# A change to a kernel

A Trainium2 kernel in raw Bass. Each change is traced through the code before it is run; then its result is given, and at the end why.

## The inputs

From the reference program:

~~~python
D_MODEL = 1024
BATCH = 1
SEQ = 256
DEPTH = 2
HEAD_DIM = 64
HGRN_WIDTH = D_MODEL // 4
HGRN_HEADS = HGRN_WIDTH // HEAD_DIM
HGRN_KEY_DIM = HEAD_DIM
HGRN_VAL_DIM = HEAD_DIM
HGRN_KEY_WIDTH = HGRN_HEADS * HGRN_KEY_DIM
HGRN_CHUNK = 64
ATTN_WIDTH = 3 * D_MODEL // 8
ATTN_HEADS = ATTN_WIDTH // HEAD_DIM
DILATED_PAIRS = ((128, 1), (512, 4), (2048, 16))
ATTN_BLOCK = 128
NUM_BUCKETS = 32
MAX_DISTANCE = 2048
SSM_WIDTH = D_MODEL - HGRN_WIDTH - ATTN_WIDTH
SSM_HEADS = SSM_WIDTH // HEAD_DIM
SSM_GROUPS = 2
SSM_STATE = 128
SSM_CONV = 4
SSM_CHUNK = 64
SSM_CONV_CH = SSM_WIDTH + 2 * SSM_GROUPS * SSM_STATE
MIX_WIDTH = HGRN_WIDTH + ATTN_WIDTH + SSM_WIDTH
IN_SIZES = (HGRN_KEY_WIDTH, HGRN_KEY_WIDTH, HGRN_WIDTH, HGRN_WIDTH, ATTN_WIDTH, ATTN_WIDTH, ATTN_WIDTH, SSM_WIDTH, SSM_CONV_CH, SSM_HEADS)
IN_COLS = 2 * HGRN_KEY_WIDTH + 2 * HGRN_WIDTH + 3 * ATTN_WIDTH + SSM_WIDTH + SSM_CONV_CH + SSM_HEADS
PEER_HEADS = 8
PEER_NKEYS = 128
PEER_DKEY = 128
def setup_inputs(seed=0):
    out = dict(first_inputs(seed))
    for name, value in second_inputs(seed + 1).items():
        if name != "x":
            out[name + "_2"] = value
    return out
def setup_inputs(seed=0):
    import zlib
    import numpy as np
    out = dict(_drawn_inputs(seed))
    spreads = {}
    factors = {'hgrn_norm_w': 5.056,
     'q_norm_w': 8.0,
     'k_norm_w': 8.0,
     'rel_bias': 2.783,
     'ssm_d': 4.402,
     'ffn_norm_w': 8.0,
     'ret_gn_2': 8.0,
     'sg_ln_2': 8.0,
     'norm_xa_2': 8.0,
     'norm_mem_2': 8.0,
     'norm_ffn_2': 3.745,
     'final_norm_2': 2.852}
    for name, (base, spread) in spreads.items():
        noise = np.random.default_rng([zlib.crc32(name.encode()), seed]).standard_normal(out[name].shape)
        drawn = base * np.exp(spread * noise) if base else spread * noise
        out[name] = jnp.asarray(drawn.astype(out[name].dtype))
    for name, factor in factors.items():
        out[name] = (out[name] * factor).astype(out[name].dtype)
    return out
~~~

## The kernel

This version passes the check below. Parts that the changes do not touch are left out, as marked.

~~~python
from collections import defaultdict
from contextlib import ExitStack, contextmanager
import numpy as np
import concourse.bass as bass
from concourse import mybir
ALU = mybir.AluOpType
ACT = mybir.ActivationFunctionType
AX = mybir.AxisListType
F32 = mybir.dt.float32
F32R = mybir.dt.float32r
U32 = mybir.dt.uint32
P = 128
T = 256
D = 1024
TT = T // P
KD = D // P
# ... lines 17 to 21 left out
HG_HEADS, AT_HEADS, SS_HEADS = 4, 6, 6
HG_W, AT_W, SS_W = HG_HEADS * HEAD, AT_HEADS * HEAD, SS_HEADS * HEAD
# ... lines 24 to 26 left out
IN1 = 4 * HG_W + 3 * AT_W + SS_W + CONV_CH + SS_HEADS
# ... lines 28 to 74 left out
def second_chunks():
    def keys(l, pair):
        return [((l, "k", pair, n), "xa_k_2", l, 4 * n, 4, 256 * pair, 256) for n in range(2)]
    def values(l, half):
        return [((l, "v", half, n), "xa_v_2", l, 2 * n, 2, 512 * half, 512) for n in range(4)]
    chunks = []
    for l in range(DEPTH):
# ... lines 82 to 99 left out
        chunks.extend(values(l, 0) if l else [c for pair in range(4) for c in keys(l, pair)])
        for h in range(4):
            columns4(("q", h), "xa_q_2", 256 * h)
        chunks.extend(values(l, 1) if l else values(l, 0) + values(l, 1))
# ... lines 104 to 115 left out
            for n in range(KF // 2):
                rows2(("w", half, n), "w2_2", n, 512 * half)
    return chunks
# ... lines 119 to 125 stand in the diff
AT = {c[0]: g for g, c in enumerate(CHUNKS)}
COLUMNS = {"w_in": IN1, "w_out": D, "peer_w_query": D, "w_in_2": IN2, "w_a_out_2": D, "w_b_out_2": D, "w_c_out_2": D,
           "w_o_2": D, "xa_q_2": D, "xa_k_2": D, "xa_v_2": D, "xa_o_2": D, "w1_2": D_FF, "w3_2": D_FF, "w2_2": D}
ROWS = {"w_a_out_2": 256, "w_b_out_2": 512, "w_c_out_2": 256, "w2_2": D_FF}
HYBRID_PARAMS = {}
for _name, _n in [("attn_norm", KD), ("ffn_norm", KD), ("mix_norm", KD), ("q_norm", 1), ("k_norm", 1),
                  ("conv_w", 4 * CONV_TILES), ("conv_b", CONV_TILES), ("dt_bias", 1), ("a_log", 1), ("d_skip", SS_HEADS)]:
    HYBRID_PARAMS[_name] = (sum(n for _, n in HYBRID_PARAMS.values()), _n)
N_HYBRID = sum(n for _, n in HYBRID_PARAMS.values())
SECOND_PARAMS = {}
for _name, _n in [("norm_mix", KD), ("norm_xa", KD), ("norm_mem", KD), ("norm_ffn", KD), ("ret_gn", 4),
                  ("conv_w", 6), ("sg_b", 4), ("sg_ln", 256), ("sg_w", 512)]:
    SECOND_PARAMS[_name] = (sum(n for _, n in SECOND_PARAMS.values()), _n)
N_SECOND = sum(n for _, n in SECOND_PARAMS.values())
# ... lines 140 to 146 left out
    def __init__(self, before=None):
# ... lines 148 to 153 left out
    def count(self, name=None, stream=None):
        counted = stream or self.own_name
        self.counts[counted] += 1
        if name:
            name = self.named(name)
            assert name not in self.steps.marks, name
            self.steps.marks[name] = (counted, [(loop, base[counted]) for loop, _, base in self.path],
                                      self.counts[counted])
        return self.steps.semaphores[counted], 16 if stream else 1
# ... lines 163 to 209 left out
    def at(self, name, back=0):
        if self.steps.known is None:
            return self.steps.semaphores["dma_start"], 1
        marks = self.steps.known.marks
        if self.named(name) in marks:
            return self.value(*marks[self.named(name)], back)
        last = [f"{name}@hybrid{DEPTH - 1}"]
        return self.value(*marks[next(k for k in (name, *last) if k in marks)], back)
# ... lines 218 to 245 left out
        at = 2 * (T + P) + REL + n * P
# ... lines 247 to 250 left out
        at = h * (T + P)
# ... lines 252 to 254 left out
    at = 4 * (T + P)
# ... lines 256 to 261 left out
def build(nc, dram, out, steps):
    ctx = ExitStack()
    with ctx:
# ... lines 265 to 277 left out
        COMMON = sb("common_sb", [P, N_COMMON])
# ... lines 279 to 327 left out
        PS = ctx.enter_context(nc.psum_tensor("ps", [P, 8, 512], F32))
        IDENT, FLIP = COMMON[:, 0:P], COMMON[:, P:2 * P]
# ... lines 330 to 362 left out
        (MIX, BIAS, DT, DC, CD, HANK, QKT, SUM, RISE, GRAM, CROSS, RESET, DIAGONAL, ROOT), _ = carve(
            mix_at, TT * D, AT_HEADS * (T + P), 6 * T, T, TT * 64, AT_HEADS * T, 6 * T, 2 * T, 2 * T, 4 * T, 2 * T, 2 * T,
            TT * P, T)
        MIX = split(MIX, "p (t d) -> p t d", t=TT)
        DT = split(DT, "p (k t) -> p k t", k=6)
# ... lines 368 to 397 left out
        MEMX, MEM_NEXT = GT[:, 0:TT * D], GT[:, TT * D:2 * TT * D]
        FF_DIAGONAL, FF_ROOT = MT[:, 0:TT * P], MT[:, TT * P:TT * P + T]
        QX, SX, PTX = QKVG[:, 0:KD * T], GT[:, 0:TT * 4 * T], GT[:, TT * 4 * T:2 * TT * 4 * T]
        ABC, RT, R = DM[:, 0:4 * T], SCR_[:, 2 * T:6 * T], QKR
        MEMX, MV, MER = (split(a, "p (t n) -> p t n", t=TT) for a in (MEMX, MV, MER))
        MT, MK, MEM_NEXT, QX = (split(a, "p (k t) -> p k t", k=KD) for a in (MT, MK, MEM_NEXT, QX))
# ... lines 404 to 406 left out
        QKVG, ZG, GT, QKR, R, VN, YC = (split(a, "p (t n) -> p t n", t=TT) for a in (QKVG, ZG, GT, QKR, R, VN, YC))
        DM = split(DM, "p (h s) -> p h s", h=RET_HEADS)
        WSM = split(WSM, "p (g n) -> p g n", g=4)
        SX = split(SX, "p (h t m) -> p h t m", h=4, t=TT)
        PTX = split(PTX, "p (h k t) -> p h k t", h=4, k=TT)
# ... lines 412 to 421 left out
        def weight_block(sp, blocks, tag, l, j):
            name, k0, k, c0, w = blocks[j]
# ... lines 424 to 459 left out
        def front_low(v, *chunks):
            for j, n in chunks:
                v.e.wait_ge(*v.at(f"h{j}c{n}_hi"))
                v.e.tensor_tensor(front_raw(j, n, RAW_LO), front_raw(j, n, RAW), front_hi(j, n).bitcast(F32), ALU.subtract) \
                    .then_inc(*v.count(f"h{j}c{n}_lo"))
        def front_chunk(pe, j, n, tag, x, free=()):
# ... lines 466 to 573 left out
        def product(pe, tag, blocks, j, kind, src, bank, free=(), first=True, last=True):
# ... lines 575 to 617 left out
        def hybrid_pool(p):
            for l in p.layers("hybrid", DEPTH):
# ... lines 620 to 631 left out
                p.e.memset(DT[:, 5, :], 1.0).then_inc(*p.count("dt_clear"))
# ... lines 633 to 647 left out
        def hybrid_scalar(a, l):
# ... lines 649 to 705 left out
            def tokens_out(j):
                _, _, _, c0, w = HYBRID_BLOCKS[j]
                a.e.wait_ge(*a.at(f"h{j}_mm"))
                for t in range(TT):
                    a.e.activation(U[:, t, c0 - 768:c0 - 768 + w], PS[:, 2 * (j % 2) + t, 0:w], ACT.Copy,
                                   scale=STAT[:, 54 + t:55 + t]) \
                        .then_inc(*a.count(f"h{j}_ev" if t else None))
# ... lines 713 to 769 left out
            a.e.activation(DT[0:SS_HEADS, 3, :], DT[0:SS_HEADS, 2, :], ACT.Exp).then_inc(*a.count())
            a.e.activation(STAT[0:SS_HEADS, 56:57], hpar("a_log")[0:SS_HEADS], ACT.Exp).then_inc(*a.count())
            a.e.wait_ge(*a.mine())
            a.e.activation(DT[0:SS_HEADS, 3, :], DT[0:SS_HEADS, 3, :], ACT.Ln, bias=1.0).then_inc(*a.count("dt_log"))
            for n in range(5):
                a.e.wait_ge(*a.at(f"pt{n}"))
                w = min(4, 18 - 4 * n) * P
                a.e.activation(PT.rearrange("p h k t -> p (h k t)")[:, n * 512:n * 512 + w], PS[:, PROB_BANKS[n], 0:w],
                               ACT.Copy).then_inc(*a.count(f"pt{n}_ev"))
# ... lines 779 to 933 left out
        def hybrid_tensor(pe, l):
# ... lines 935 to 955 left out
            def piece(j, n):
                free = [f"h{j - 2}_ev"] + (["pt4_ev"] if j == 7 else [])
                front_chunk(pe, j, n, f"@in{l}", (HT_HI, HT_LO), free if n == 0 else ())
            def head_pairs():
                return [(h, 64 * (h % 2), h // 2) for h in range(HG_HEADS)]
            def gram(name, keys, queries, bank, free):
                pe.e.wait_ge(*pe.at(free))
# ... lines 963 to 968 left out
            def level(span, bank, free):
                pe.e.wait_ge(*pe.at(f"w{span}"))
                w = DECAYED[span].rearrange("p (c t) -> p c t", c=2)
                gram(f"gram{span}", w, w, bank, free)
            def query_turn(half):
                for t in range(TT):
                    pe.e.wait_ge(*pe.at(f"h{8 + half}_x{t}"))
                    for k in range(4):
                        m = pe.e.transpose(PS[:, 4 + 2 * t + half, k * P:(k + 1) * P],
                                           X[:, t, half * 512 + k * P:half * 512 + (k + 1) * P], IDENT)
# ... lines 979 to 1021 left out
            for c in range(6):
                for t in range(TT):
                    m = pe.e.transpose(PS[:, 5 + c // 2, (c % 2) * T + t * P:(c % 2) * T + (t + 1) * P],
                                       QKN[:, t, c * P:(c + 1) * P], IDENT)
# ... lines 1026 to 1047 left out
            for n in range(18):
# ... lines 1049 to 1054 left out
                m = pe.e.transpose(PS[:, PROB_BANKS[n // 4], (n % 4) * P:(n % 4 + 1) * P], src, IDENT)
# ... lines 1056 to 1058 left out
            piece(6, 3)
            pe.e.wait_ge(*pe.at("dc"))
            pe.e.wait_ge(*pe.at("pt4_ev"))
# ... lines 1062 to 1073 stand in the diff
                for c in range(3):
                    m = pe.e.transpose(PS[:, t, c * P:(c + 1) * P], XC[:, c, t * P:(t + 1) * P], IDENT)
            m.then_inc(*pe.count("xs_t"))
# ... lines 1077 to 1112 left out
            for j, n in QUERY_ORDER:
                if (j, n) == (10, 1):
                    query_turn(1)
                if (j, n) == (10, 2):
                    pe.e.wait_ge(*pe.at("n2_diagonal"))
                    pe.e.matmul(PS[:, 4, 0:T], ONES.broadcast_to([P, P]), DIAGONAL, start=True, stop=True) \
# ... lines 1119 to 1167 left out
            for t in range(TT):
                for c in range(3):
                    m = pe.e.transpose(PS[:, t, c * P:(c + 1) * P], HKR[:, t, c, :], IDENT)
# ... lines 1171 to 1258 left out
        def lower_bounds(v):
# ... lines 1260 to 1265 left out
            v.e.tensor_tensor(off, off, LB[:, 0:2].unsqueeze(1).broadcast_to([P, DEPTH, 2]), ALU.mult) \
# ... lines 1267 to 1273 left out
        def hybrid_vector(v, l):
            def bc(ap, n):
                return ap.unsqueeze(2).broadcast_to([P, ap.shape[1], n])
# ... lines 1277 to 1284 left out
            if l:
                front_low(v, (0, 0))
                enter_add(v, l, 0, 0)
                front_low(v, (0, 1))
# ... lines 1289 to 1299 left out
            front_low(v, *([(0, 2)] if l else [(0, 0), (0, 1)]))
            enter_scaled(v, l, weight, 0, 1)
            enter_scaled(v, l, weight, 1, 1)
            if l == 0:
                front_low(v, (0, 2))
# ... lines 1305 to 1307 left out
            front_low(v, (0, 3), (1, 0))
            v.e.wait_ge(*v.at(f"rows@in{l}"))
            v.e.tensor_copy(ROOT, PS[:, 4, 0:T]).then_inc(*v.count(f"root@in{l}"))
            front_low(v, (1, 1))
# ... lines 1312 to 1316 left out
            rows = ROOT.unsqueeze(1).broadcast_to([P, 2, T])
            v.e.wait_ge(*v.at("h0_mm"))
            v.e.wait_ge(*v.mine())
            v.e.tensor_tensor(FS, PS[:, 1, :].rearrange("p (c t) -> p c t", c=2), rows, ALU.mult) \
# ... lines 1321 to 1326 stand in the diff
                v.e.tensor_scalar(FS[:, c, :], FS[:, c, :], STAT[:, 2 + c:3 + c], STAT[:, c:c + 1], ALU.mult,
                                  ALU.add).then_inc(*v.count())
            v.e.wait_ge(*v.mine())
# ... lines 1330 to 1332 left out
            late = FS.rearrange("p c t -> p (c t)").rearrange("p (n i) -> p n i", i=2)
            flat_q, flat_k = (a.rearrange("p c t -> p (c t)") for a in (HQ, KEY))
            v.e.tensor_tensor(w[:, :, 1], flat_q.rearrange("p (n i) -> p n i", i=2)[:, :, 1], late[:, :, 1], ALU.mult) \
# ... lines 1336 to 1342 stand in the diff
            v.e.tensor_tensor_scan(SUM, RESET, LOGF, 0.0, ALU.mult, ALU.add) \
                .then_inc(*v.count("sum"))
            v.e.wait_ge(*v.mine())
            def fall(span, to):
                n = T // span
                b = SUM.rearrange("p (n s) -> p n s", n=n)
                v.e.tensor_tensor(to, b, b[:, :, span - 1:span].broadcast_to([P, n, 2 * span]), ALU.subtract) \
                    .then_inc(*v.count(f"fall{span}"))
            v.e.tensor_tensor(W64.rearrange("p c n s -> p (c n) s"), chunks[0],
# ... lines 1352 to 1358 stand in the diff
            v.e.tensor_tensor(W128[:, :, 1, :], W64[:, :, 1, :], k4[:, :, 1, :], ALU.mult).then_inc(*v.count())
            v.e.tensor_tensor(W128[:, :, 2, :], rise[:, :, 2, :], q4[:, :, 2, :], ALU.mult).then_inc(*v.count())
            v.e.wait_ge(*v.mine())
# ... lines 1362 to 1367 left out
            for n, k in ((0, 1), (3, 2)):
                v.e.tensor_tensor(W128[:, :, n, :], W64[:, :, n, :],
                                  rise[:, :, k, CHUNK - 1:CHUNK].broadcast_to([P, 2, CHUNK]), ALU.mult) \
                    .then_inc(*v.count("w128" if n else None))
            front_low(v, (2, 2))
            for span in SPANS[1:-1]:
                fall(span, DECAYED[span].rearrange("p (n s) -> p n s", s=2 * span))
            front_low(v, (2, 3))
# ... lines 1376 to 1381 left out
            front_low(v, (3, 0), (3, 1))
            grams = GRAM.rearrange("p (n t) -> p n t", t=P)
            v.e.wait_ge(*v.at("merge32"))
            for n, span in enumerate(MASKED + [0]):
                at = 2 * (T + P) + REL + n * P
                mask = PHASE[:, at:at + P] if span else IDENT
# ... lines 1388 to 1391 left out
                v.e.copy_predicated(grams, mask.bitcast(U32).unsqueeze(1).broadcast_to([P, 8, P]),
                                    PS[:, bank:bank + 2, :].rearrange("p i (n t) -> p (i n) t", t=P)) \
                    .then_inc(*v.count(f"merge{span}"))
                front_low(v, FRONT[FRONT.index((3, 2)) + n])
                if l == 0 and n == 1:
                    v.e.wait_ge(*v.at("bias_ev"))
                    v.e.tensor_tensor(BIAS0, BIAS1[:, :, P:T], PHASE[:, T:T + P].unsqueeze(1).broadcast_to([P, AT_HEADS, P]),
                                      ALU.add).then_inc(*v.count())
                if l == 0 and n == 3:
                    v.e.tensor_tensor(BIAS1, BIAS1, PHASE[:, 0:T].unsqueeze(1).broadcast_to([P, AT_HEADS, T]), ALU.add) \
# ... lines 1402 to 1412 left out
            front_low(v, (5, 0))
            o, sq = HEADS, HEADS_SQ
            front_low(v, (5, 1))
# ... lines 1416 to 1429 left out
            front_low(v, (5, 2))
# ... lines 1431 to 1435 left out
            front_low(v, (5, 3))
# ... lines 1437 to 1450 left out
            front_low(v, (6, 0))
# ... lines 1452 to 1458 left out
            front_low(v, (6, 1))
# ... lines 1460 to 1462 left out
            v.e.tensor_tensor(DT[0:SS_HEADS, 0, :], PS[0:SS_HEADS, 3, T:2 * T], ROOT[0:SS_HEADS], ALU.mult).then_inc(*v.count())
# ... lines 1464 to 1467 left out
            z, neg, soft, cum = (DT[0:SS_HEADS, k, :] for k in (1, 2, 3, 4))
            v.e.tensor_scalar(z, DT[0:SS_HEADS, 0, :], hpar("dt_bias")[0:SS_HEADS], None, ALU.add) \
# ... lines 1470 to 1472 left out
            front_low(v, (6, 2))
            conv(1, LATE)
            front_low(v, (6, 3))
# ... lines 1476 to 1479 left out
            v.e.tensor_scalar(soft, neg, STAT[0:SS_HEADS, 56:57], -1.0, ALU.mult, ALU.mult).then_inc(*v.count())
            v.e.wait_ge(*v.mine())
            v.e.tensor_tensor_scan(cum, DT[0:SS_HEADS, 5, :], soft, 0.0, ALU.mult, ALU.add).then_inc(*v.count())
            v.e.wait_ge(*v.mine())
            v.e.tensor_copy(DC[0:SS_HEADS, :], cum).then_inc(*v.count())
            v.e.tensor_copy(DC[32:32 + SS_HEADS, :], neg).then_inc(*v.count("dc"))
            conv(3, LATE, "conv")
            v.e.wait_ge(*v.at("at_exp5"))
            v.e.reciprocal(STAT[:, 32:44], STAT[:, 12:24]).then_inc(*v.count())
            v.e.wait_ge(*v.at("cd_t"))
# ... lines 1490 to 1499 stand in the diff
                                         ALU.subtract, ALU.add) \
                    .then_inc(*v.count(f"dec{h // 3}" if h % 3 == 2 else None))
            v.e.wait_ge(*v.at("xs_t"))
            for t in range(TT):
                x = PS[:, t, 0:SS_W].rearrange("p (h d) -> p h d", d=HEAD)
                v.e.tensor_tensor(XDT[:, t, :].rearrange("p (h d) -> p h d", d=HEAD), x,
                                  bc(CD[:, t, 32:32 + SS_HEADS], HEAD), ALU.mult).then_inc(*v.count())
                v.e.tensor_tensor(XSK[:, t, :].rearrange("p (h d) -> p h d", d=HEAD), x,
                                  bc(hpar("d_skip"), HEAD), ALU.mult).then_inc(*v.count("xdt" if t else None))
            for g in (1, 0):
# ... lines 1510 to 1512 left out
                v.e.tensor_tensor(d, d, PS[:, 4 + 3 * g, 0:T + P].unsqueeze(1).broadcast_to([P, 3, T + P]),
                                  ALU.mult).then_inc(*v.count(f"dec_bc{g}"))
            front_low(v, (8, 0))
# ... lines 1516 to 1548 left out
            front_low(v, (8, 1))
# ... lines 1550 to 1558 left out
            front_low(v, (9, 0), (9, 1))
# ... lines 1560 to 1563 left out
            front_low(v, (8, 2), (8, 3), (9, 2), (9, 3))
# ... lines 1565 to 1571 left out
            front_low(v, (10, 0))
# ... lines 1573 to 1577 left out
            front_low(v, (10, 1))
            scaled_piece(v, "n2", (4, 6), norm, 0, 1)
            scaled_piece(v, "n2", (4, 6), norm, 1, 1)
            front_low(v, (11, 0))
# ... lines 1582 to 1584 left out
            for t in range(TT):
                v.e.tensor_scalar(DIAGONAL[:, t * P:(t + 1) * P], IDENT, STAT[:, 54 + t:55 + t], None, ALU.mult) \
                    .then_inc(*v.count("n2_diagonal" if t else None))
            front_low(v, (11, 1), (10, 2), (10, 3))
            v.e.wait_ge(*v.at("n2_rows"))
            v.e.tensor_copy(ROOT, PS[:, 4, 0:T]).then_inc(*v.count())
            front_low(v, (11, 2), (11, 3))
            v.e.wait_ge(*v.mine())
            v.e.tensor_tensor(HT[:, :, :], HT[:, :, :], ROOT.unsqueeze(1).broadcast_to([P, KD, T]), ALU.mult).then_inc(*v.count("ht"))
            for j in (10, 11):
                v.e.wait_ge(*v.at(f"h{j}_mm"))
                for b in range(2):
                    h = 4 * (j - 10) + 2 * b
                    v.e.tensor_tensor(PQ[:, h:h + 2, :], PS[:, 2 * (j % 2) + b, :].rearrange("p (h t) -> p h t", h=2), rows,
                                      ALU.mult).then_inc(*v.count(f"h{j}_ev" if b else None))
# ... lines 1600 to 1606 left out
            def hot(n):
                at = n * GROUP
                numbers = IOTA.unsqueeze(1).broadcast_to([P, GROUP, P])
# ... lines 1610 to 1695 left out
        def add_to_x(v, tag, blocks, js):
            for j in js:
                c0 = blocks[j][3]
                v.e.wait_ge(*v.at(f"{tag}{j}_mm"))
                for t in range(TT):
                    x = X[:, t, c0:c0 + 512]
                    v.e.tensor_tensor(x, PS[:, 2 * (j % 2) + t, :], x, ALU.add) \
                        .then_inc(*v.count(f"{tag}{j}_ev" if t else None))
        def top_keys(v, t):
            S = SC[:, t, :, :]
            v.e.wait_ge(*v.at(f"key_ev{t}"))
            def best(scores, spare, values, index, n):
                v.e.wait_ge(*v.mine())
                v.e.tensor_copy(LB[:, 14:15], COMMON[:, 0:1]).then_inc(*v.count())
                for c in range(n):
                    v.e.max(values(c)[:, 0:8], scores(c)).then_inc(*v.count())
                v.e.wait_ge(*v.mine())
                v.e.tensor_copy(LB[:, 14:15], COMMON[:, 0:1]).then_inc(*v.count())
                for c in range(n):
                    v.e.max_index(index(c)[:, 0:8], values(c)[:, 0:8], scores(c)).then_inc(*v.count())
                for c in range(n):
                    v.e.match_replace(spare(c), values(c)[:, 0:8], scores(c), -BIG).then_inc(*v.count())
                v.e.wait_ge(*v.mine())
                v.e.tensor_copy(LB[:, 14:15], COMMON[:, 0:1]).then_inc(*v.count())
                for c in range(n):
                    v.e.max(values(c)[:, 8:16], spare(c)).then_inc(*v.count())
                v.e.wait_ge(*v.mine())
                v.e.tensor_copy(LB[:, 14:15], COMMON[:, 0:1]).then_inc(*v.count())
                for c in range(n):
                    v.e.max_index(index(c)[:, 8:16], values(c)[:, 8:16], spare(c)).then_inc(*v.count())
# ... lines 1726 to 1773 left out
            for c in range(2):
                v.e.copy_predicated(
# ... lines 1776 to 1778 left out
                    topf[:, :, c, 1::2].unsqueeze(2).broadcast_to([P, PEER_HEADS, TOPK, TOPK // 2])).then_inc(*v.count())
# ... lines 1780 to 1820 left out
        def load_chunk(sp, g):
            _, src, l, k0, k, c0, w = CHUNKS[g]
# ... lines 1823 to 1838 left out
        def wide(ap):
            return ap.rearrange("p k t -> p (k t)")
        def norm_squares(a, tag, ready, only=None, to=SCR):
# ... lines 1842 to 1881 left out
        def norm_turn(pe, tag, banks, free=()):
# ... lines 1883 to 1890 left out
        def raw_turn(pe, tag, added, half, banks, free=()):
# ... lines 1892 to 1910 left out
        def low_piece(v, tag, t, half, to=HT_LO):
            o = (slice(None), slice(4 * half, 4 * half + 4), slice(t * P, (t + 1) * P))
            v.e.wait_ge(*v.at(f"{tag}_h{t}{half}"))
            v.e.tensor_tensor(to[o], HT[o], HT_HI[o].bitcast(F32), ALU.subtract) \
                .then_inc(*v.count(f"{tag}_l{t}{half}"))
# ... lines 1916 to 1924 left out
        def add_half(v, name, bank, half, last, first=None, rooted=False):
# ... lines 1926 to 1945 left out
        def second_pool(p):
# ... lines 1947 to 1963 left out
            p.e.dma_start(mem_next, wide(MEM_NEXT)).then_inc(*p.count("mem_next_out", "dma_spill"))
            after("mem_next_out")
            after(done(0, "v", 1, 3))
            p.e.dma_start(wide(MT), mem_next).then_inc(*p.count("mem_next_in", "dma_spill"))
# ... lines 1968 to 1972 left out
        def second_scalar(a):
            state = {"g": 0}
            def upto(*key):
                end = min(AT[key] + 3, len(CHUNKS) - 1)
                while state["g"] <= end:
                    split_scalar(a, state["g"])
                    state["g"] += 1
            def out_of_bank(to, bank, name, func=ACT.Copy, scale=1.0):
                a.e.activation(to, PS[:, bank, :], func, scale=scale).then_inc(*a.count(name))
            def keys_out(l, pair):
                upto(l, "k", pair, 1)
                a.e.wait_ge(*a.at(done(l, "k", pair, 1)))
                out_of_bank(wide(MK[:, 2 * pair:2 * pair + 2, :]), KEY_BANKS[l][pair], f"k{l}{pair}_ev")
            def values_out(l, half):
                upto(l, "v", half, 3)
                a.e.wait_ge(*a.at(done(l, "v", half, 3)))
                for t in range(TT):
                    out_of_bank(MV[:, t, half * 512:(half + 1) * 512], VALUE_BANKS[half] + t,
                                f"v{l}{half}_ev" if t else None)
            def mem_high(l, ready):
                for t, half in PIECES:
# ... lines 1994 to 1996 left out
            for l in range(DEPTH):
# ... lines 1998 to 2018 left out
                if l:
                    a.e.wait_ge(*a.at(done(l, "s", 0, 1)))
                    out_of_bank(wide(ABC[:, 0:2, :]), 0, f"ax{l}_ev")
# ... lines 2022 to 2027 left out
                if l:
                    a.e.wait_ge(*a.at(done(l, "s", 2, 1)))
                    out_of_bank(wide(ABC[:, 2:4, :]), 2, f"ab{l}_ev")
# ... lines 2031 to 2033 left out
                for j in MIXED:
# ... lines 2035 to 2065 left out
                    for t in range(TT):
                        out_of_bank(to[:, t, c0:c0 + 512], 2 * (j % 2) + t, f"s{l}{j}_ev" if t else None, func,
                                    1.0 if l else STAT[:, 54 + t:55 + t])
                for half in range(2):
                    upto(l, *(("b", 1, 1), ("o", 1, 0))[half])
                    for t in range(TT):
                        a.e.wait_ge(*a.at(f"mg{l}_t{t}{half}"))
                        a.e.activation(HT_HI[:, 4 * half:4 * half + 4, t * P:(t + 1) * P],
                                       PS[:, MERGE_BANKS[half] + t, :].rearrange("p (k n) -> p k n", k=4), ACT.Copy) \
                            .then_inc(*a.count(f"mg{l}_h{t}{half}"))
                upto(l, "o", 1, 2)
                norm_squares(a, f"nq{l}", added(f"o{l}"), 0)
                norm_high(a, f"nq{l}", PIECES[:2])
                upto(l, "o", 1, 3)
                norm_squares(a, f"nq{l}", added(f"o{l}"), 1)
                upto(l, "v" if l else "k", 0, 0)
                norm_high(a, f"nq{l}", PIECES[2:])
                norm_root(a, f"nq{l}")
# ... lines 2084 to 2089 left out
                    keys_out(0, 3)
                else:
                    values_out(1, 0)
# ... lines 2093 to 2099 stand in the diff
                        c = 2 * h + t
                        a.e.activation(SX[:, h, t, :], PS[:, 4 + h, t * T:(t + 1) * T], ACT.Exp,
                                       bias=STAT[:, 8 + c:9 + c], scale=STAT[:, 56 + t:57 + t], accum_out=STAT[:, 16 + c:17 + c]) \
                            .then_inc(*a.count(f"xe{l}{h}" if t else None))
                def probs_out(h, *key):
                    upto(l, *key)
                    a.e.wait_ge(*a.at(f"ptx{l}{h}"))
                    out_of_bank(PTX[:, h, :, :].rearrange("p k t -> p (k t)"), 2 + h % 2, f"ptx{l}{h}_ev")
                def heads_high(h, *key):
                    upto(l, *key)
                    a.e.wait_ge(*a.at(f"xo{l}{h}"))
                    out_of_bank(wide(HT_HI[:, 2 * h:2 * h + 2, :]), 4 + h, f"xo{l}{h}_h")
# ... lines 2112 to 2142 left out
                else:
                    upto(l, "x", 1, 1)
                    norm_squares(a, f"nf{l}", added(f"x{l}"), 0)
                    norm_high(a, f"nf{l}", PIECES[:2])
                    upto(l, "x", 1, 3)
                    norm_squares(a, f"nf{l}", added(f"x{l}"), 1)
                    norm_high(a, f"nf{l}", PIECES[2:])
                    norm_root(a, f"nf{l}")
                for n in range(D_FF // 256):
                    upto(l, "f", n, 0, 1)
                    if l == 0:
# ... lines 2154 to 2156 left out
                        out_of_bank(SILU[:, n % 2, :], 2 * (n % 2), f"silu{l}{n}", ACT.Silu)
# ... lines 2158 to 2162 left out
                    a.e.activation(wide(FF_HI[:, 2 * n:2 * n + 2, :]), FF[:, n % 2, :], ACT.Copy) \
                        .then_inc(*a.count(f"ff_hi{l}{n}"))
                upto(l, "w", 1, KF // 2 - 1)
        def second_tensor(pe):
            HEAD_IN = (HT_HI, HT_LO)
            def channels(key, bank, x=HEAD_IN, free=(), between=None):
                g, n = AT[key], key[-1]
                pe.e.wait_ge(*pe.at(f"c{g}_lo"))
                for name in free:
                    pe.e.wait_ge(*pe.at(name))
                hi, lo = chunk_view(g, 256, W_HI[:, g % HI_SLOTS, :]), chunk_view(g, 256, RAW_LO[:, g % RAW_SLOTS, :])
                for c in range(2):
                    for kc in range(4):
                        for i, (w, y) in enumerate(((hi, x[0]), (hi, x[1]), (lo, x[0]))):
                            m = pe.e.matmul(PS[:, bank, c * T:(c + 1) * T], w[:, kc, c * P:(c + 1) * P], y[:, 4 * n + kc, :],
                                            start=n == 0 and c == 0 and kc == 0 and i == 0,
                                            stop=n == 1 and kc == 3 and i == 2, skip_group_check=True)
                    if between and c == 0:
                        between()
                m.then_inc(*pe.count(f"c{g}_mm"))
            def tokens(key, bank, k0, first, last, x=HEAD_IN, free=(), first_half=None):
                g = AT[key]
                pe.e.wait_ge(*pe.at(f"c{g}_lo"))
                for name in free:
                    pe.e.wait_ge(*pe.at(name))
                hi, lo = chunk_view(g, 512, W_HI[:, g % HI_SLOTS, :]), chunk_view(g, 512, RAW_LO[:, g % RAW_SLOTS, :])
                for t in range(TT):
                    o = slice(t * P, (t + 1) * P)
                    for kc in range(2):
                        for i, (y, w) in enumerate(((x[0], hi), (x[0], lo), (x[1], hi))):
                            m = pe.e.matmul(PS[:, bank + t, :], y[:, k0 + kc, o],
# ... lines 2194 to 2198 left out
            def keys(l, pair, n, free=()):
                channels((l, "k", pair, n), KEY_BANKS[l][pair], (MT_HI, MT_LO), free)
            def values(l, half, n, free=()):
                tokens((l, "v", half, n), VALUE_BANKS[half], 2 * n, n == 0, n == 3, (MT_HI, MT_LO), free)
# ... lines 2203 to 2205 left out
            def turn(tag, src, n, bank):
                for t in range(TT):
                    for k in range(n):
                        m = pe.e.transpose(PS[:, bank + t, k * P:(k + 1) * P], src[:, t, k * P:(k + 1) * P], IDENT)
                    m.then_inc(*pe.count(f"{tag}_t{t}"))
            def merged(l, half):
                wait(f"merged{l}{half}")
                for t in range(TT):
                    for k in range(4):
                        at = half * 512 + k * P
                        m = pe.e.transpose(PS[:, MERGE_BANKS[half] + t, k * P:(k + 1) * P], MER[:, t, at:at + P], IDENT)
                    m.then_inc(*pe.count(f"mg{l}_t{t}{half}"))
            for l in range(DEPTH):
# ... lines 2219 to 2224 left out
                for pair, n in PAIR_ORDER:
                    if l == 0 and (pair, n) == (2, 0):
                        root_rows(pe, DEPTH, QKR_FLAT[:, 0:T])
                    channels((l, "s", pair, n), pair, free=[f"nx1_l1{n}" if l else f"l1{n}@in{DEPTH}"]
                             + ([f"k1{pair}_ev"] if l and pair >= 2 and n == 0 else [])
# ... lines 2230 to 2233 left out
                for j in MIXED:
                    free = ([f"z{l}", f"ax{l}_ev"] if j == 6 else [f"ab{l}_ev"] + (["k13_ev"] if l else []) if j == 7
                            else [f"s{l}{j - 2}_ev"])
                    for n in range(4):
                        tokens((l, "s", j, n), 2 * (j % 2), 2 * n, n == 0, n == 3, free=free if n == 0 else [])
                    if l == 0 and j == 6:
                        for t in range(TT):
                            wait(f"mem_xn{t}")
                            for half in range(2):
                                for k in range(4):
                                    m = pe.e.transpose(PS[:, 4 + 2 * t + half, k * P:(k + 1) * P],
                                                       SCR[:, t, half * 512 + k * P:half * 512 + (k + 1) * P], IDENT)
                                m.then_inc(*pe.count(f"mem_t{t}{half}"))
                    if j == 8:
# ... lines 2248 to 2250 left out
                        for t in range(TT):
                            for k in range(4):
                                m = pe.e.transpose(PS[:, 4 + t, k * P:(k + 1) * P], QKR[:, t, k * P:(k + 1) * P], IDENT)
# ... lines 2254 to 2283 left out
                for half in range(2):
                    bank = BRANCH_BANKS[half]
                    x = ([YA_HI[:, k, :] for k in range(2)], [BRANCH_LO[:, k, :] for k in range(2)])
                    branch(pe, l, "a", half, 0, bank[0], True, True, x,
                           [f"ya{l}_lo", f"s{l}{14 + half}_ev"])
# ... lines 2289 to 2296 left out
                def out(half, n):
                    tokens((l, "o", half, n), 2 - 2 * half, 2 * n, n == 0, n == 3,
                           free=[f"mg{l}_l1{n // 2}", f"mul{l}{'b' if half else 'a'}1"])
# ... lines 2300 to 2307 left out
                raw_turn(pe, f"nq{l}", f"o{l}", 0, NQ_BANKS, [f"mg{l}_l10", f"mg{l}_l11"])
# ... lines 2309 to 2319 left out
                else:
                    values(1, 0, 0, ["o110"])
                    raw_turn(pe, "nq1", "o1", 1, NQ_BANKS)
                    values(1, 0, 1)
                    values(1, 0, 2)
# ... lines 2325 to 2332 stand in the diff
                        for c in range(2):
                            m = pe.e.matmul(PS[:, 4 + h, t * T:(t + 1) * T], QX[:, 2 * h + c, t * P:(t + 1) * P],
                                            MK[:, 2 * h + c, :], start=c == 0, stop=c == 1)
                    m.then_inc(*pe.count(f"xs{l}{h}"))
                def probs(h):
                    wait(f"xp{l}{h}", f"v{l}0_ev" if h < 2 else f"ptx{l}{h - 2}_ev")
                    for k in range(TT):
                        for t in range(TT):
                            m = pe.e.transpose(PS[:, 2 + h % 2, k * T + t * P:k * T + (t + 1) * P],
                                               SX[:, h, t, k * P:(k + 1) * P], IDENT)
                    m.then_inc(*pe.count(f"ptx{l}{h}"))
                def heads(h):
                    wait(f"ptx{l}{h}_ev", f"v{l}{h // 2}_ev")
# ... lines 2346 to 2350 left out
                def attended(half, n):
                    tokens((l, "x", half, n), 4 * half, 2 * n, n == 0, n == 3,
                           free=[f"xo{l}{n}_l", f"v{l}1_ev"] + ([f"xo{l}1_l"] if half else []))
# ... lines 2354 to 2360 left out
                if l == 0:
                    values(0, 0, 0, ["q00_ev", "q01_ev"])
                    scores(3)
                    for n in range(1, 4):
# ... lines 2365 to 2371 stand in the diff
                values(l, 1, 2)
                probs(1)
                heads(0)
                values(l, 1, 3)
# ... lines 2376 to 2396 left out
                def ff_root():
                    wait("ff_diagonal")
                    pe.e.matmul(PS[:, 6, 0:T], ONES.broadcast_to([P, P]), FF_DIAGONAL, start=True, stop=True) \
                        .then_inc(*pe.count("ff_rows"))
                for n in range(D_FF // 256):
                    if l and n == 0:
                        channels((l, "f", 0, 0, 0), 0, free=["nf1_l10", "x110"],
                                 between=lambda: raw_turn(pe, "nf1", "x1", 1, LAST_BANKS[1]))
                        channels((l, "f", 0, 1, 0), 1)
                        channels((l, "f", 0, 0, 1), 0, free=["nf1_l11"])
                        ff_root()
                        channels((l, "f", 0, 1, 1), 1)
                        continue
                    for i in range(2):
                        for m in range(2):
                            free = [f"nf{l}_l{PIECES[2 * m + 1][0]}{m}"] if n == 0 else []
                            if m == 0 and n >= 2:
                                free.append(f"ff{l}{n - 2}" if i else f"rooted{l}{n - 2}" if l else f"silu{l}{n - 2}")
                            elif m == 0 and n == 0:
                                free += [f"k1{i}_ev", "x010"]
                            channels((l, "f", n, i, m), 2 * (n % 2) + i, free=free)
# ... lines 2418 to 2422 left out
        def branch(pe, l, tag, half, n, bank, first, last, x, free):
            g = AT[l, tag, half, n]
            pe.e.wait_ge(*pe.at(f"c{g}_lo"))
            for name in free:
# ... lines 2427 to 2435 left out
        def second_vector(v):
# ... lines 2437 to 2440 left out
            def upto(*key, ahead=3):
                end = min(AT[key] + ahead, len(CHUNKS) - 1)
                while state["g"] <= end:
                    split_vector(v, state["g"])
                    state["g"] += 1
# ... lines 2446 to 2475 left out
            def mem_scaled(l, to, name):
                for t, half in PIECES:
                    v.e.wait_ge(*v.at(f"mem_t{t}{half}"))
                    w = MEMW[:, l * KD + 4 * half:l * KD + 4 * half + 4].unsqueeze(2).broadcast_to([P, 4, P])
# ... lines 2480 to 2482 left out
            def mem_low(l):
                for t, half in PIECES:
                    o = (slice(None), slice(4 * half, 4 * half + 4), slice(t * P, (t + 1) * P))
                    v.e.wait_ge(*v.at(f"mt{l}_h{t}{half}"))
                    v.e.tensor_tensor(MT_LO[o], MT[o], MT_HI[o].bitcast(F32), ALU.subtract) \
                        .then_inc(*v.count(f"mt{l}_l{t}{half}"))
            for l in range(DEPTH):
                if l == 0:
# ... lines 2491 to 2520 left out
                    v.e.tensor_tensor(ABC[:, 0:2, :], PS[:, 0, :].rearrange("p (c t) -> p c t", c=2),
                                      SQUARE.unsqueeze(1).broadcast_to([P, 2, T]), ALU.mult).then_inc(*v.count("ax0_ev"))
# ... lines 2523 to 2530 left out
                v.e.wait_ge(*v.at(f"ax{l}_ev"))
# ... lines 2532 to 2547 left out
                if l == 0:
                    v.e.wait_ge(*v.at(done(0, "s", 2, 1)))
                    v.e.tensor_tensor(ABC[:, 2:4, :], PS[:, 2, :].rearrange("p (c t) -> p c t", c=2),
                                      ROOT.unsqueeze(1).broadcast_to([P, 2, T]), ALU.mult).then_inc(*v.count("ab0_ev"))
                v.e.wait_ge(*v.at(f"ab{l}_ev"))
                v.e.tensor_tensor(YA, YA, ABC[:, 2:4, :], ALU.mult).then_inc(*v.count(f"conv{l}"))
                v.e.wait_ge(*v.at("second_const_in"))
                v.e.tensor_tensor(WSM, spar("sg_w").rearrange("p (g n) -> p g n", g=4),
                                  tri.unsqueeze(1).broadcast_to([P, 4, P]), ALU.mult).then_inc(*v.count())
                if l == 0:
                    mem_norm()
                upto(l, "s", 6, 3)
                if l == 0:
# ... lines 2561 to 2566 stand in the diff
                C, S = ([w[:, t, :].unsqueeze(1).broadcast_to([P, 8, 32]) for t in range(TT)] for w in (cos, sin))
                for t in range(TT):
# ... lines 2569 to 2575 stand in the diff
                    for c, op in ((0, ALU.subtract), (1, ALU.add)):
                        v.e.tensor_tensor(to[:, :, c, :], parts[:, 4 * t + 2 * c, :, :],
                                          parts[:, 4 * t + 2 * c + 1, :, :], op) \
                            .then_inc(*v.count(f"rot{l}" if t and c else None))
# ... lines 2580 to 2590 left out
                v.e.wait_ge(*v.at(f"s{l}9_ev"))
                v.e.wait_ge(*v.mine())
                center(f"ln{l}", lambda t: ZG[:, t, 256:512], lambda t: VN[:, t, :], TT, 98)
                v.e.tensor_tensor(VN, VN, spar("sg_ln").unsqueeze(1).broadcast_to([P, TT, 256]), ALU.mult) \
# ... lines 2595 to 2600 left out
                v.e.wait_ge(*v.at(f"s{l}8_ev"))
# ... lines 2602 to 2614 left out
                for t in range(TT):
                    v.e.wait_ge(*v.at(f"rr{l}_t{t}"))
                    w = spar("ret_gn").unsqueeze(2).broadcast_to([P, 4, P])
                    v.e.tensor_tensor(RT[:, :, t * P:(t + 1) * P], PS[:, 4 + t, :].rearrange("p (k n) -> p k n", k=4),
                                      w, ALU.mult).then_inc(*v.count(f"rr{l}_m{t}"))
                for t in range(TT):
                    o = (slice(None), slice(0, 4), slice(t * P, (t + 1) * P))
                    v.e.wait_ge(*v.at(f"rr{l}_h{t}"))
                    v.e.tensor_tensor(BRANCH_LO[:, 2:6, t * P:(t + 1) * P], RT[o], BRANCH_HI[o].bitcast(F32),
                                      ALU.subtract).then_inc(*v.count(f"rr{l}_l{t}"))
                for t in range(TT):
                    v.e.wait_ge(*v.at(f"yc{l}_h{t}"))
                    v.e.tensor_tensor(BRANCH_LO[:, 6:8, t * P:(t + 1) * P],
                                      PS[:, 6 + t, 0:2 * P].rearrange("p (k n) -> p k n", k=2),
                                      BRANCH_HI[:, 4:6, t * P:(t + 1) * P].bitcast(F32), ALU.subtract) \
                        .then_inc(*v.count(f"yc{l}_l{t}"))
                v.e.wait_ge(*v.mine())
                def gated(n, half, *key):
                    upto(l, *key)
                    v.e.wait_ge(*v.at(done(l, *key)))
                    v.e.wait_ge(*v.at(f"s{l}{10 + 2 * n + half}_ev"))
                    bank, o = BRANCH_BANKS[half][n], slice(half * 512, (half + 1) * 512)
# ... lines 2637 to 2644 left out
                def merged_low(half, *key):
                    upto(l, *key)
                    for t in range(TT):
                        o = (slice(None), slice(4 * half, 4 * half + 4), slice(t * P, (t + 1) * P))
                        v.e.wait_ge(*v.at(f"mg{l}_h{t}{half}"))
                        v.e.tensor_tensor(HT_LO[o], PS[:, MERGE_BANKS[half] + t, :].rearrange("p (k n) -> p k n", k=4),
                                          HT_HI[o].bitcast(F32), ALU.subtract).then_inc(*v.count(f"mg{l}_l{t}{half}"))
# ... lines 2652 to 2662 left out
                raw_pieces(v, f"nq{l}", NQ_BANKS, spar("norm_xa"), 0)
# ... lines 2664 to 2666 left out
                raw_pieces(v, f"nq{l}", NQ_BANKS, spar("norm_xa"), 1)
                norm_rstd(v, f"nq{l}")
                v.e.tensor_scalar(STAT[:, 56:58], STAT[:, 54:56], 1.0 / 16, None, ALU.mult).then_inc(*v.count())
                def softmax(h, *key):
# ... lines 2671 to 2681 left out
                    v.e.tensor_tensor(SX[:, h, :, :], SX[:, h, :, :],
                                      STAT[:, 24 + c:26 + c].unsqueeze(2).broadcast_to([P, TT, T]), ALU.mult) \
                        .then_inc(*v.count(f"xp{l}{h}"))
                def heads_low(h, *key):
                    upto(l, *key)
                    v.e.wait_ge(*v.at(f"xo{l}{h}_h"))
                    v.e.tensor_tensor(wide(HT_LO[:, 2 * h:2 * h + 2, :]), PS[:, 4 + h, :],
                                      wide(HT_HI[:, 2 * h:2 * h + 2, :]).bitcast(F32), ALU.subtract) \
                        .then_inc(*v.count(f"xo{l}{h}_l"))
# ... lines 2691 to 2913 left out
~~~

## The check

Each version is built for the chip and then run in the instruction-level simulator with its race detector on. The run must end, and the outputs must be finite and agree with the reference within bounds. A version can fail by a data race, a semaphore race, a deadlock, NaN or inf, wrong values, a read of memory that it has not written, or a refusal by the build. The simulator fills memory that was never written with NaN and refuses most reads of bytes that still belong to an earlier tile.

## Change 1, to the kernel above

~~~diff
--- before.py
+++ after.py
@@ -119,7 +119,7 @@
 MIXED = range(6, 16)
 PIECES = ((0, 0), (1, 0), (0, 1), (1, 1))
 KEY_BANKS = ((2, 3, 0, 1), (0, 1, 2, 3))
-VALUE_BANKS, QUERY_BANKS, MERGE_BANKS, BRANCH_BANKS = (2, 0), (2, 3, 0, 1), (6, 4), ((0, 4, 6), (2, 0, 4))
+VALUE_BANKS, QUERY_BANKS, MERGE_BANKS, BRANCH_BANKS = (2, 0), ((2, 3, 0, 1), (0, 1, 2, 3)), (6, 4), ((0, 4, 6), (2, 0, 4))
 NX_BANKS, NQ_BANKS, NF_BANKS = (4, 6), (6, 4), (6, 4)
 LAST_BANKS = ((6, 7), (1, 2))
 CHUNKS = second_chunks()
@@ -1062,12 +1062,15 @@
             for t in range(TT):
                 m = pe.e.transpose(PS[:, 4, t * P:(t + 1) * P], DC[:, t * P:(t + 1) * P], IDENT)
             m.then_inc(*pe.count("cd_t"))
-            for h in range(SS_HEADS):
-                m = pe.e.matmul(PS[:, 5 + h // 2, (h % 2) * T:(h % 2 + 1) * T],
-                                IDENT[0:SS_HEADS, h:h + 1].broadcast_to([SS_HEADS, P]), DT[0:SS_HEADS, 4, :],
-                                start=True, stop=True)
-            m.then_inc(*pe.count("cum_rows"))
+            def cum_rows(g):
+                for h in range(2, SS_HEADS) if g else range(2):
+                    m = pe.e.matmul(PS[:, 5 + h // 2, (h % 2) * T:(h % 2 + 1) * T],
+                                    IDENT[0:SS_HEADS, h:h + 1].broadcast_to([SS_HEADS, P]), DT[0:SS_HEADS, 4, :],
+                                    start=True, stop=True)
+                m.then_inc(*pe.count(f"cum_rows{g}"))
+            cum_rows(1)
             piece(7, 0)
+            cum_rows(0)
             pe.e.wait_ge(*pe.at("xc6"))
             pe.e.wait_ge(*pe.at("h6_ev"))
             for t in range(TT):
@@ -1321,6 +1324,8 @@
                 .then_inc(*v.count("forget_in"))
             v.e.scalar_tensor_tensor(HQ, PS[:, 0, :].rearrange("p (c t) -> p c t", c=2), HEAD ** -0.5, rows, ALU.mult,
                                      ALU.mult).then_inc(*v.count("h0_ev"))
+            if l:
+                front_low(v, (2, 0))
             v.e.wait_ge(*v.mine())
             v.e.wait_ge(*v.at("forget_gate"))
             for c in range(2):
@@ -1336,7 +1341,7 @@
                 .then_inc(*v.count())
             v.e.wait_ge(*v.mine(1))
             v.e.tensor_copy(w[:, :, 0], flat_k.rearrange("p (n i) -> p n i", i=2)[:, :, 0]).then_inc(*v.count("w1"))
-            front_low(v, (2, 0))
+            front_low(v, (2, 1) if l else (2, 0))
             v.e.wait_ge(*v.at("reset"))
             v.e.wait_ge(*v.at("log_forget"))
             chunks = [a.rearrange("p (n s) -> p n s", s=CHUNK) for a in (SUM, LOGF)]
@@ -1352,7 +1357,8 @@
                               chunks[0][:, :, CHUNK - 1:CHUNK].broadcast_to([P, 8, CHUNK]), ALU.subtract) \
                 .then_inc(*v.count("fall64"))
             fall(32, DECAYED[32].rearrange("p (n s) -> p n s", s=64))
-            front_low(v, (2, 1))
+            if l == 0:
+                front_low(v, (2, 1))
             v.e.wait_ge(*v.at("decay64"))
             q4, k4 = (a.rearrange("p c (n s) -> p c n s", s=CHUNK) for a in (HQ, KEY))
             rise = RISE.rearrange("p (c n s) -> p c n s", c=2, s=CHUNK)
@@ -1490,10 +1496,11 @@
             v.e.tensor_copy(CD, PS[:, 4, 0:T].rearrange("p (t n) -> p t n", t=TT)[:, :, 0:64]).then_inc(*v.count("cd_read"))
             front_low(v, (7, 0), (7, 1))
             v.e.wait_ge(*v.mine())
-            v.e.wait_ge(*v.at("cum_rows"))
             mask = PHASE[:, T + P:2 * (T + P)]
             for h in (3, 4, 5, 0, 1, 2):
                 row = PS[:, 5 + h // 2, (h % 2) * T:(h % 2 + 1) * T]
+                if h % 3 == 0:
+                    v.e.wait_ge(*v.at(f"cum_rows{h // 3}"))
                 v.e.scalar_tensor_tensor(DEC[:, h, 0:T], row, CD[:, 0, h:h + 1], mask[:, 0:T], ALU.subtract,
                                          ALU.add).then_inc(*v.count())
                 v.e.scalar_tensor_tensor(DEC[:, h, T:T + P], row[:, P:T], CD[:, 1, h:h + 1], mask[:, T:T + P],
@@ -2093,7 +2100,7 @@
                 def query_out(h):
                     upto(l, "q", h, 1)
                     a.e.wait_ge(*a.at(done(l, "q", h, 1)))
-                    out_of_bank(wide(QX[:, 2 * h:2 * h + 2, :]), QUERY_BANKS[h], f"q{l}{h}_ev")
+                    out_of_bank(wide(QX[:, 2 * h:2 * h + 2, :]), QUERY_BANKS[l][h], f"q{l}{h}_ev")
                 def softmax_exp(h):
                     a.e.wait_ge(*a.at(f"xm{l}{h}"))
                     for t in range(TT):
@@ -2325,8 +2332,8 @@
                     values(1, 0, 3)
                 def query(h):
                     for n in range(2):
-                        free = [f"nq{l}_l{PIECES[2 * n + 1][0]}{n}"] + ([f"k0{h}_ev"] if l == 0 else ["v10_ev", "o111"])
-                        channels((l, "q", h, n), QUERY_BANKS[h], free=free if h == 0 or n == 0 else [])
+                        free = [f"nq{l}_l{PIECES[2 * n + 1][0]}{n}"] + ([f"k0{h}_ev"] if l == 0 else ["o111"] if h < 2 else ["v10_ev"])
+                        channels((l, "q", h, n), QUERY_BANKS[l][h], free=free if h == 0 or n == 0 else [])
                 def scores(h):
                     wait(f"q{l}{h}_ev", f"k{l}{h}_ev")
                     for t in range(TT):
@@ -2365,7 +2372,7 @@
                         values(0, 0, n)
                     values(0, 1, 0, ["q03_ev"])
                 else:
-                    values(1, 1, 0, ["q12_ev", "q13_ev"])
+                    values(1, 1, 0, ["q10_ev", "q11_ev"])
                     scores(3)
                 values(l, 1, 1)
                 probs(0)
@@ -2561,6 +2568,7 @@
                     mem_scaled(0, MT, "mem_m")
                     upto(l, "s", 7, 0)
                     mem_scaled(1, MEM_NEXT, "mem_next")
+                    upto(l, "s", 7, 1)
                     mem_low(0)
                 v.e.wait_ge(*v.at(f"s{l}6_ev"))
                 parts = MER.rearrange("p t (m g n) -> p (t m) g n", m=4, n=32)
@@ -2569,7 +2577,7 @@
                     x = QKVG[:, t, 0:512].rearrange("p (g c n) -> p g c n", g=8, c=2)
                     for n, (c, w) in enumerate(((0, C), (1, S), (0, S), (1, C))):
                         v.e.tensor_tensor(parts[:, 4 * t + n, :, :], x[:, :, c, :], w[t], ALU.mult).then_inc(*v.count())
-                    upto(l, "s", 7, t)
+                    upto(l, "s", 7, t if l else t + 2)
                 v.e.wait_ge(*v.mine())
                 for t in range(TT):
                     to = QKR[:, t, :].rearrange("p (g c n) -> p g c n", g=8, c=2)
~~~

### Trace

1. The hunks, in order.
 - `QUERY_BANKS` becomes one tuple per layer: layer 0 keeps (2,3,0,1), layer 1 gets (0,1,2,3).
 - `hybrid_tensor`: the six `cum_rows` matmuls split into `cum_rows(1)` (h 2 to 5) before `piece(7, 0)` and `cum_rows(0)` (h 0, 1) after it. PSUM banks 5 to 7, marks `cum_rows1` and `cum_rows0`.
 - `hybrid_vector`: for l = 1, `front_low` of (2,0) moves before the `forget_gate` wait and (2,1) to the old place of (2,0). `RAW_LO` slots, marks `h2c0_lo` and `h2c1_lo`.
 - The DEC loop waits at h = 3 and h = 0 in place of one wait.
 - `query_out` and `query` index by l; layer 1's free list is `o111` for h < 2, else `v10_ev`.
 - `values(1, 1, 0)` waits for `q10_ev`, `q11_ev` in place of `q12_ev`, `q13_ev`.
 - `second_vector`: an `upto(l, "s", 7, 1)` before `mem_low(0)`, and `t + 2` for layer 0 in the rotation loop.

2. `cum_rows`, matmul side. `5 + h // 2` gives: h=2 bank 6 columns 0:256, h=3 bank 6 columns 256:512, h=4 and 5 bank 7. These carry `cum_rows1`. h=0 and 1 fill bank 5 and carry `cum_rows0`. TensorE matmuls complete in program order by the Trainium skill's TensorE page, so the increment on the last one covers the group. Each is `start=True, stop=True`. Does the start at h=3 damage h=2 in bank 6? The PSUM page says the flag clears bits and not data, and nothing accumulates onto h=2. That closes.

3. `cum_rows`, reader side. Order is 3, 4, 5, 0, 1, 2. At h=3, `h % 3 == 0` and the wait is `cum_rows1`; banks 6, 7, 7 are read. At h=0 the wait is `cum_rows0`; bank 5 is read twice. h=2 reads bank 6, covered by `cum_rows1`. During the reads of banks 6 and 7 the TensorE may be writing banks 2, 3 (`piece(7, 0)`, bank pair 2·(7%2)) and 5: other banks, no collision. The later transposes into banks 0 and 1 are also disjoint.

4. Does the delay of `cum_rows(0)` close a cycle? `piece(7, 0)` needs `h7c0_lo`, `h5_ev` and `pt4_ev`. `front_low(v, (7, 0), (7, 1))` stands before the DEC loop on the Vector queue, after `cd_read`, and `cd_t` is incremented before `cum_rows(1)`. `pt4_ev` is already waited for by the TensorE before this block. `h5_ev` is among left-out lines; an h5 eviction depending on `dec0` would be needed for a cycle, and no printed line shows that. `cum_rows(0)` waits for nothing else. Its input `DT[0:SS_HEADS, 4, :]` is `cum`, written before the `dc` mark that the TensorE has waited for; the printed Vector code between does not rewrite row 4. No fault found.

5. Is the old mark `cum_rows` still asked for? The printed readers are all converted. A leftover in an unprinted line cannot be judged.

6. The moved `front_low` in layer 1. Sequence for l=1: ..., `h0_ev`, (2,0), wait `forget_gate`, ..., `w1`, (2,1), wait `log_forget`, ..., (2,2), (2,3). For l=0: (2,0) after `w1`, (2,1) after `fall(32, ...)`. Each chunk is made once per layer, so the assertion `name not in self.steps.marks` holds, and order stays ascending.

7. Can `h2c0_hi` depend on something the Vector engine does later? `forget_in`, which the scalar gate presumably needs, and `h0_ev`, which `piece(2, 0)` needs through `h{j-2}_ev`, are both issued before the new call. A cycle exists only if the ScalarE puts its split of (2,0) behind the log of the forget gate. That order sits in lines 649 to 705, left out. The old code already needed (2,0) before its `log_forget` wait, which does not by itself settle the new place; the deciding line is unseen. For (2,1), its new place follows `w1`, after all Vector inputs to the log are issued, so ScalarE work on `sum`, `fall64` or `fall32` could hold it; also unseen. No printed line makes a cycle.

8. Query banks in layer 1. Prior occupants: `out(half, n)` uses `2 - 2 * half`, so half 0 is in banks 2, 3 and half 1 in banks 0, 1. `values(1, 0, n)` then uses banks 2, 3. Query 0 writes bank 0 and query 1 bank 1: their last reader is the add of o half 1, of which `o111` is the last piece, and the free list is applied at h=0 and at n=0 for h=1. Queries 2 and 3 write banks 2 and 3, last read by the ScalarE for `v10_ev`, counted on the t=1 copy. Both wait for it at n=0, and the n=1 matmuls follow in TensorE order. Does omitting `v10_ev` for h=0 let a write meet the ScalarE's read? That read is in banks 2, 3 and the write in 0, 1, so no.

9. Reuse after the queries. `values(1, 1, 0)` writes banks 0, 1, now holding q0 and q1, and waits for `q10_ev`, `q11_ev`: matching. Next, `probs(0)` and `probs(1)` write `2 + h % 2`, banks 2 and 3, holding q2 and q3. Their waits name only `xp` and `v10_ev`. Is the read of q2 and q3 ordered? `scores(3)` precedes `probs(0)` on the TensorE and waits for `q13_ev`; `q12_ev` was issued earlier on the same ScalarE queue, in the order of query evictions. So the needed order holds transitively. `query_out` reads `QUERY_BANKS[l][h]`, the bank written.

10. Layer 0 retains banks (2,3,0,1) with `k0{h}_ev`, and KEY_BANKS[0] is the same tuple. `values(0, 0, 0)` in banks 2, 3 waits for `q00_ev`, `q01_ev`. Unchanged and matching.

11. The new `upto` in layer 0. `end = AT[key] + 3`: (7,1) reaches chunk (8,0); before, (7,0) reached (7,3). Rotation trips now reach (8,1) at t=0 and (8,2) at t=1; before, the last was (8,0). Layer 1 keeps its keys. `state["g"]` only rises, so no chunk is split twice.

12. Can `c{g}_hi` of (8,0) wait on `mem_low(0)`, or that of (8,2) on `rot0`? The ScalarE's `upto` looks three ahead as well, so for (8,2) it must reach the j=7 key (7,3). Its weight slots are freed by TensorE products of j=7, whose lows through (7,3) the Vector engine has already made, and whose free list is `ab0_ev`, already issued. The TensorE transposes between j=6 and j=7 need `mem_xn`, from `mem_norm()` earlier. `tokens` of j=8 need `s06_ev`; the QKR transposes that need the rotation come after those tokens. `mem_high(0)` on the ScalarE needs `mem_m`, issued before the new line. So wherever `mem_high` stands, its Vector inputs are present. The exact ScalarE order at j=6 and 7 is left out, but no printed dependency returns to `mem_low` or `rot0`.

13. Data hazard of earlier splits: `split_vector` writes `RAW_LO[g % RAW_SLOTS]`. Its body is left out; the call moves in time only, so its own waits decide, and none is removed.

14. Weighing. The riskiest new accesses are the TensorE writes of `probs` into banks 2 and 3 after queries 2 and 3, closed by `scores(3)` waiting for `q13_ev`, and the bank 5 reads, closed by `cum_rows0`. What remains is a possible deadlock from the earlier `front_low` or `upto`, resting on unseen ScalarE order. The forecast is that the version passes.

Verdict before the run: it passes the check (chance of passing: 83 in 100).

### Result

The version passed the check. It also gave the right result on a Trainium2 chip.

## Why change 1 passed

A near version failed with a data race:

~~~text
PsumBankConflict: PSUM bank conflict (core 0): PE WRITE(ps) and the earlier DVE READ(ps) both use PSUM bank 6, partitions 0-31, and nothing orders them: the earlier instruction is DVE instruction #155 and engine PE is only synchronized with DVE instructions through #152.
[cut]
~~~

From that version to this one:

~~~diff
--- before.py
+++ after.py
@@ -1064,5 +1064,5 @@
             m.then_inc(*pe.count("cd_t"))
             def cum_rows(g):
-                for h in range(3 * g, 3 * g + 3):
+                for h in range(2, SS_HEADS) if g else range(2):
                     m = pe.e.matmul(PS[:, 5 + h // 2, (h % 2) * T:(h % 2 + 1) * T],
                                     IDENT[0:SS_HEADS, h:h + 1].broadcast_to([SS_HEADS, P]), DT[0:SS_HEADS, 4, :],
~~~

The riskiest place is PSUM bank 6, which holds two heads: `5 + h // 2` sends h = 2 to its columns 0:256 and h = 3 to 256:512. The line `for h in range(2, SS_HEADS) if g else range(2)` cuts the heads at a bank boundary. `cum_rows(1)` writes banks 6 and 7, and `cum_rows(0)` writes only bank 5.

The Vector loop runs 3, 4, 5, 0, 1, 2. After waiting for `cum_rows1` it reads banks 6, 7 and 7 while the TensorE may still be in `piece(7, 0)`, banks 2 and 3, or in `cum_rows(0)`, bank 5. Head 2 is read later from the already finished bank 6.

The near version used `range(3 * g, 3 * g + 3)`. Its late group 0 included h = 2 and so wrote bank 6 after `piece(7, 0)`, with no wait for the Vector read of head 3. The message names a PE write against an earlier DVE read in bank 6, partitions 0-31. The message does not name the heads, but the one line that differs moves only h = 2's matmul, and the Vector reads of bank 6 between the two marks are those of h = 3, so the pair is h = 2's matmul and an h = 3 `scalar_tensor_tensor`.

The rule is in the message and in the Trainium skill's PSUM page: two engines must be kept apart by bank and quadrant, even on disjoint columns.

The trace in hindsight. The forecast was right. Steps 2 and 3 decided it: they put h = 2 and 3 in bank 6 under `cum_rows1`, and found the late TensorE writes in banks 2, 3 and 5 and the later transposes in banks 0 and 1.

Recounted: QUERY banks, the `2 - 2 * half` banks, and the `upto` ends (8,0), (8,1) and (8,2), the last taking the left-out chunk order as plain.

Step 14 ranks `probs` and bank 5 as riskiest, while the near run shows that the split of bank 6 was.

Steps 4, 7, 12 and 13 rested on left-out lines, and step 9 partly on an unseen eviction order. The pass settles their doubts about deadlock and races for this build in the simulator; the chip run shows only a right result.

To carry over. When a group of matmuls is split under two semaphore marks so that another engine can start reading early, list the PSUM bank of each output and check that no bank read between the wait for the first mark and the wait for the second is written by the later group, even at other columns, unless that write is ordered after the read.
